# A change to a kernel

A Trainium2 kernel in raw Bass. Each change is traced through the code before it is run; then its result is given, and at the end why.

## The inputs

From the reference program:

~~~python
D_MODEL = 1024
BATCH = 1
SEQ = 512
DEPTH = 2
N_A_LAYERS = DEPTH // 2
N_B_LAYERS = DEPTH - N_A_LAYERS
LRU_WIDTH = D_MODEL * 3 // 2
LRU_BLOCKS = 16
LRU_BLOCK_W = LRU_WIDTH // LRU_BLOCKS
CONV_WIDTH = 4
LRU_C = 8.0
N_Q_HEADS = 16
N_KV_HEADS = 2
GROUP = N_Q_HEADS // N_KV_HEADS
HEAD_DIM = 64
ATT_WIDTH = N_Q_HEADS * HEAD_DIM
WINDOW = 128
BLOCK = 128
EPS = 1e-6
DEPTH_2 = 1
GRID_W = 64
A_HEADS = D_MODEL // (2 * HEAD_DIM)
A_KV_HEADS = A_HEADS // 4
A_WINDOW = 128
A_BLOCK = 128
B_HEADS = D_MODEL // (2 * HEAD_DIM)
B_KH_MAX = 8
B_KW = 16
D_FF = 4 * D_MODEL
A_WIDTH = A_HEADS * HEAD_DIM
A_KV_WIDTH = A_KV_HEADS * HEAD_DIM
B_WIDTH = B_HEADS * HEAD_DIM
IN_WIDTH = A_WIDTH + 2 * A_KV_WIDTH + 3 * B_WIDTH + 2 * D_MODEL
_drawn_inputs = setup_inputs
def setup_inputs(seed=0):
    out = dict(first_inputs(seed))
    for name, value in second_inputs(seed + 1).items():
        if name != "x":
            out[name + "_2"] = value
    return out
def setup_inputs(seed=0):
    import zlib
    import numpy as np
    out = dict(_drawn_inputs(seed))
    spreads = {}
    factors = {'a_norm_g': 5.0,
     'a_gate_r_b': 8.0,
     'a_gate_i_b': 8.0,
     'kv_norm_g': 8.0,
     'k_norm_g': 8.0,
     'b_norm_g': 8.0,
     'q_norm_g': 8.0,
     'sinks': 27.527,
     'norm_mix_2': 8.0,
     'b_gate_2': 200.0,
     'sink_2': 8.0,
     'rpb_2': 43.338,
     'norm_mlp_2': 25.368,
     'norm_final_2': 22.863}
    for name, (base, spread) in spreads.items():
        noise = np.random.default_rng([zlib.crc32(name.encode()), seed]).standard_normal(out[name].shape)
        drawn = base * np.exp(spread * noise) if base else spread * noise
        out[name] = __import__('jax').numpy.asarray(drawn.astype(out[name].dtype))
    for name, factor in factors.items():
        out[name] = (out[name] * factor).astype(out[name].dtype)
    return out
~~~

## The kernel

This version passes the check below. Parts that the changes do not touch are left out, as marked.

~~~python
import concourse.bass as bass
from concourse import mybir
from contextlib import ExitStack
import numpy as np
F = mybir.dt.float32
R = mybir.dt.float32r
ACT = mybir.ActivationFunctionType
ALU = mybir.AluOpType
S = 512
D = 1024
KD = 8
LW = 1536
NBLK = 4
UT = 8
# ... lines 15 to 21 stand in the diff
               ("br", 12), ("bi", 12), ("lam", 12), ("bg", 16), ("gq", 1), ("gk", 1), ("sinks", 16), ("sink2", 8)]:
    PAR[_n] = (PAR_N, PAR_N + _w)
    PAR_N += _w
CST = {}
CST_N = 0
for _n, _w in [("ones", 128), ("qs1", 8), ("qs2", 4), ("eps", 1), ("hind", 2), ("ident", 128), ("perm", 128), ("D1", 256),
               ("D2", 384)]:
    CST[_n] = (CST_N, CST_N + _w)
    CST_N += _w
SL1 = [2.0 ** (-0.5 * (h + 1)) for h in range(16)]
SL2 = [2.0 ** (-1.0 * (h + 1)) for h in range(8)]
HBR, HBI, P4, N4, HBG, NSK, NSK2, GQ8, TMP = 0, 12, 24, 36, 48, 64, 80, 88, 96
class Stream:
    def __init__(self, e):
        self.e, self.had = e, {}
    def wait_ge(self, sem, value):
        if self.had.get(id(sem), 0) < value:
            self.had[id(sem)] = value
            self.e.wait_ge(sem, value)
def merge(lanes):
    heads = []
    for n, lane in enumerate(lanes):
        tick = next(lane, None)
        if tick is not None:
            heads.append((tick, n, lane))
    while heads:
        first = min(heads, key=lambda h: (h[0], h[1]))
        heads.remove(first)
        tick = next(first[2], None)
        if tick is not None:
            heads.append((max(tick, first[0]), first[1], first[2]))
class Chunks:
# ... lines 54 to 59 stand in the diff
        self.bank[name], self.before[name], self.user[b] = b, self.user.get(b), name
    def run(self, name, k0, k1, k):
        for i in range(k0, k1):
# ... lines 63 to 74 stand in the diff
        for name in names:
            self.run(name, 0, ks, k)
        for name in names:
            self.run(name, ks, k, k)
    def one(self, name, k):
        self.take(name)
        self.run(name, 0, k, k)
    def seq(self, names, k, head, ks):
        self.group(names[:head], k, ks)
        for name in names[head:]:
            self.one(name, k)
def gemm_plan():
    ch = Chunks()
    for g in range(4):
        if g == 0:
            for c in range(3):
                ch.take(("conv", c))
            for i in range(0, KD, 2):
                for c in range(3):
                    ch.run(("conv", c), i, i + 2, KD)
        else:
            for c in range(3 * g, 3 * g + 3):
# ... lines 97 to 106 stand in the diff
    for c in range(1, 4):
        ch.one(("bq", c), KD)
    ch.one(("kv", 1), KD)
    ch.ring = 2
    for c in range(4, 16):
        ch.one(("bq", c), KD)
    ch.ring = 3
    ch.group([("wb", j) for j in range(3)], KD, 4)
    ch.ring = 7
    for j in range(3, KD):
        ch.one(("wb", j), KD)
    ch.ring = 3
    ch.group([("z", 4), ("z", 5)], KD, 7)
    for c in (0, 1, 2, 3, 10, 11, 12, 13):
        ch.one(("z", c), KD)
    for c in range(4):
        ch.one(("z", 14 + c), KD)
        if c:
            ch.take(("vt", c - 1))
    ch.one(("z", 6), KD)
    ch.take(("vt", 3))
    for c in (7, 8, 9):
        ch.one(("z", c), KD)
    for j in range(KD):
        ch.one(("z", 18 + j), KD)
        ch.one(("pa", j), 4)
    ch.one(("z", 26), KD)
    ch.one(("z", 27), KD)
    ch.ring = 7
    for j in range(KD):
        ch.one(("pb", j), 4)
        if j < 6:
            ch.one(("z", 28 + j), KD)
# ... lines 140 to 144 left out
def build(nc, xT, wst, par, cst, sel, nbias, out):
    ctx = ExitStack()
    with ctx:
# ... lines 148 to 153 left out
        ch = gemm_plan()
        n_tiles = len(ch.tiles)
        assert n_tiles == wst.shape[0] * UT, (n_tiles, wst.shape)
        end = ch.end
        xt = sb("xt", [128, KD, S])
        raw_t = sb("raw", [128, NRAW, UT * 128])
        wh_t = sb("wh", [128, NHL, UT * 128], R)
        wl_t = sb("wl", [128, NHL, UT * 128], R)
# ... lines 162 to 171 left out
        bank = [ctx.enter_context(nc.psum_tensor(f"ps{i}", [128, 512], F))[:, :] for i in range(8)]
        SB, TB, PV, NB = (3, 4), (5, 6), 7, 7
        ph = ExitStack()
        xsh_t = sb("xsh", [128, 4, S], R, ph)
        xsl_t = sb("xsl", [128, 4, S], R, ph)
# ... lines 177 to 245 left out
        warm_done, tile_done, nb_done, n4_done = sem("warm_done"), sem("tile_done"), sem("nb_done"), sem("n4_done")
# ... lines 247 to 250 left out
        exp_lam, ci_done, xsh_done, th_done, gate_read, a_done, t_done, q2_done, c_done, yh_done = (
            sem(n) for n in ("exp_lam", "ci_done", "xsh_done", "th_done", "gate_read", "a_done", "t_done", "q2_done",
# ... lines 253 to 260 left out
        xsl_done, silu_done, ix_done, c2_done, scan_done, y_done = (
            sem(n) for n in ("xsl_done", "silu_done", "ix_done", "c2_done", "scan_done", "y_done"))
# ... lines 263 to 280 left out
        lo, hi = slice(0, 64), slice(64, 128)
        x_part = [0, 1, 2, 2, 3, 3, 4, 4]
        def blk(n):
            return slice(n * 128, n * 128 + 128)
        A_X = end["silu", 11] + 1
        A_END = end["wa", 7] + 1
        B_X = end["bq", 15] + 1
        B_END = end["wb", 7] + 1
        C_X = end["z", 33] + 1
        C_END = end["wc", 7] + 1
        STARTS = [0, A_END, B_END, C_END]
        DRV_ALL = 8
        ev_at, last = {}, 0.0
        for name in sorted(end, key=lambda n: end[n]):
            if name[0] not in ("gr", "gi"):
                last = max(end[name] + 1.2, last + 0.7, 20.8 if name[0] in ("conv", "silu") else 0.0)
                if name[0] == "conv" and name[1] > 1:
                    last = max(last, ev_at["conv", name[1] - 2] + 4.5)
# ... lines 299 to 301 left out
        def ev_no(name):
            return ch.frees[name][1]
        V_NO = {("v1",): 1, ("va",): 2, ("vt", 0): 3, ("vt", 1): 4, ("vt", 2): 5, ("vt", 3): 6}
        def wait_bank(q, name):
# ... lines 306 to 310 left out
            elif p[0] in ("gr", "gi"):
                q.wait_ge(gate_read, ch.frees[p][1])
            else:
                q.wait_ge(ev_done, ev_no(p))
        def unit_free(q, u):
            q.wait_ge(tile_done, UT * (u - NHL) + UT)
        def raw_there(q, u, half=1):
            if u or half:
                q.wait_ge(raw_in[u % NRAW], 16 * (u // NRAW + 1))
            else:
                q.wait_ge(raw_first, 16)
        D1, D2 = C_("D1"), C_("D2")
        jobs, t_no = [], 0
        for g in range(2):
            for n in range(NBLK):
                k0 = max(0, n - 1)
                for p in range(2):
                    jobs.append(dict(kind="s", g=g, n=n, p=p, k0=k0, nk=n + 1 - k0))
        for n in range(NBLK):
            k0, k1 = max(0, n - 1), min(NBLK, n + 2)
            for p in range(2):
                jobs.append(dict(kind="w", n=n, p=p, k0=k0, nk=k1 - k0))
        for h in range(8):
            jobs.append(dict(kind="n", h=h, p=h % 2, k0=0, nk=2))
        for m, job in enumerate(jobs):
# ... lines 336 to 342 stand in the diff
            for n in range(a, z + (2 if kind == "s" else 1)):
                sc = [("score", n, i) for i in range(4)] if n < z else []
                tu = [("turn", n - 1, kb) for kb in range(jobs[n - 1]["nk"])] if n > a and n - 1 < z else []
                pr = [("prod", n - 1, kb) for kb in range(jobs[n - 1]["nk"])] if n > a and n - 1 < z else []
                if kind == "s":
                    pr = [("prod", n - 2, kb) for kb in range(jobs[n - 2]["nk"])] if n - 2 >= a else []
                    for s in (pr[0:1], sc[0:2], pr[1:2], tu[0:1], sc[2:4], tu[1:2]):
                        todo.extend(s)
                    continue
                early = pr[0:1] if len(tu) > 3 else []
                todo.extend(sc[0:2] + tu[0:3] + early + tu[3:] + sc[2:] + [x for x in pr if x not in early])
            at = {}
            for what in todo:
                at[what] = tick
                tick += step
            return at
        step_at = {}
        for kind in SETS:
            step_at.update(plan_steps(kind))
        att_end = {k: max(t for w, t in step_at.items() if SETS[k][0] <= w[1] < SETS[k][1]) for k in SETS}
        def p_tile(m, i):
            ring = Pt1 if jobs[m]["kind"] == "s" else Pt2
# ... lines 365 to 373 left out
            if i < 3:
                return ap.rearrange("p (r c) -> p r c", r=8)[:, :, 8 + 16 * i:24 + 16 * i]
            return ap.rearrange("p (r s c) -> p r s c", r=8, s=8)[:, :, 0:8:7, :]
        def grid_inner(ap):
            return ap.rearrange("p (r c) -> p r c", r=8)[:, :, 8:56].rearrange("p r (b c) -> p b r c", b=3)
        def grid_keys(ap):
            return ap.rearrange("p (r b c) -> p b r c", r=8, b=4)
        def key_block(i, kb):
            return (i + kb) if i < 3 else 3 * kb
        def padded(v, n, g, p):
            a = 256 * n + 128 * g + 64 * (1 - p)
            return v[:, a:a + 128]
        def keys(job):
            return slice(job["k0"] * 128, (job["k0"] + job["nk"]) * 128)
        NORM_AT = [17.0, A_END + 7.0, B_END + 7.0, C_END + 7.0, 4000.0]
        X_AT = [-8.0, -5.0, 1.0, 1.5, 8.0, 8.5, 9.0, 9.5]
        SQ_AT = [-2.0, -1.0, 6.0, 7.0, 10.0, 11.0, 12.0, 13.0]
        LATE_U = {1: 4.0, 2: 11.5, 3: 16.0, 4: 20.5}
        HEAD_CHUNKS = [("kv", 0), ("bq", 0), ("bq", 1), ("bq", 2), ("bq", 3), ("bq", 4), ("bq", 5), ("bq", 6), ("bq", 7)]
        HEAD_U = [qu[0]] + [q1[:, c, :] for c in range(8)]
        def head_tick(i):
            return ev_at[HEAD_CHUNKS[i]]
# ... lines 396 to 402 stand in the diff
            g, m = c // 3, c % 3
            return ev_at["silu", c + 3] + 0.3 if g < 3 else root_tick(g) + 3.5 + 3.5 * m
        def y_tick(c):
            done = [step_at["prod", m, jobs[m]["nk"] - 1] for m in (7, 15)]
            return max(ev_at["bq", 8 + c] + 2.4, done[c // 4] + 1.4 + 1.1 * (c % 4))
        last_bank = [bank[n][:, 0:256] for n in (NB, (ch.bank["dn", 1, 7] + 1) % 7)]
        block = ctx.enter_context(nc.Block())
        @block.sync
        def _(e):
            q = Stream(e)
            def weights():
                for u in range(wst.shape[0]):
                    if u == 0:
                        yield -75
                        e.dma_start(raw_t[:, 0, 0:512], wst[0, :, 0:512]).then_inc(raw_first, 16)
                        yield -66
                        e.dma_start(raw_t[:, 0, 512:1024], wst[0, :, 512:1024]).then_inc(raw_in[0], 16)
                        continue
                    yield (-64, -60)[u - 1] if u < NRAW else 8.0 * u - 40.0
                    if u >= NRAW:
                        q.wait_ge(hi_done, u - NRAW + 2)
                        q.wait_ge(lo_done, u - NRAW + 2)
                    e.dma_start(raw_t[:, u % NRAW, :], wst[u, :, :]).then_inc(raw_in[u % NRAW], 16)
            def starts():
# ... lines 427 to 437 left out
                e.dma_start(cstt[:, a:], cst[:, a:]).then_inc(cst2_in, 16)
                yield end["wa", 0]
                q.wait_ge(yl_done, 12)
                e.dma_start(selt[:, :], sel).then_inc(sel_in, 16)
            def biases():
                for h in range(8):
                    yield end["z", 7] if h < 2 else step_at["score", 24 + h - 2, 3] + 1.0
                    if h >= 2:
                        q.wait_ge(bias_done, 4 * (24 + h - 2) + 4)
                    q.wait_ge(tile_done, B_END)
                    e.dma_start(bst[h % 2][:, :, :], nbias[h]).then_inc(bias_in[h % 2], 16)
            def stores():
                yield 5000
                for n, j in enumerate(range(NP, KD)):
                    q.wait_ge(fin_done, n + 1)
                    e.dma_start(out[:, j, :], ot[:, j, :]).then_inc(out_done, 16)
                q.wait_ge(out_done, 16 * KD)
            merge([weights(), starts(), biases(), stores()])
        @block.tensor
        def _(e):
            q = Stream(e)
            def x_ready(s, k):
# ... lines 460 to 475 stand in the diff
                    return yh_t[:, k, :], yl_t[:, k, :]
                if kind == "kv":
                    q.wait_ge(kvh_done, k + 1)
                    q.wait_ge(kvl_done, k + 1)
                    return y2h[:, k, :], y2l[:, k, :]
                if kind == "bq":
                    return x_ready(1, k)
                if kind == "wb":
                    q.wait_ge(y2h_done, k + 1)
                    q.wait_ge(y2l_done, k + 1)
                    return y2h[:, k, :], y2l[:, k, :]
                if kind == "z":
                    return x_ready(2, k)
                if kind == "pa":
                    q.wait_ge(o_done, 8 + 4)
                    q.wait_ge(ol_done, 4)
                    return yah[:, k, :], yal[:, k, :]
                if kind == "pb":
                    q.wait_ge(o_done, 8 + 4 + k + 1)
                    q.wait_ge(ol_done, 4 + k + 1)
                    return ybh[:, k, :], ybl[:, k, :]
                if kind == "wc":
                    q.wait_ge(mh_done, k + 1)
                    q.wait_ge(ml_done, k + 1)
                    return mh[:, k, :], ml[:, k, :]
                if kind == "up":
                    return x_ready(3, k)
                q.wait_ge(fh_done, 16 * name[1] + k + 1)
                q.wait_ge(fl_done, 16 * name[1] + k + 1)
                return fh[:, k, :], fl[:, k, :]
            def gemm():
                for t, (name, k, stop) in enumerate(ch.tiles):
                    yield float(t)
                    u, s = t // UT, t % UT
                    if k == 0:
                        wait_bank(q, name)
                        if name[0] == "wb" and ch.bank[name] == 2:
                            q.wait_ge(qn_done, 9)
                        if name[0] == "pb" and ch.bank[name] > 2:
                            q.wait_ge(ol_done, 8)
# ... lines 516 to 525 stand in the diff
            def norm(s, tick):
                yield tick
                parts = [ssq]
                q.wait_ge(cst_in, 16)
                if s == 0:
                    q.wait_ge(sum_done, 4)
                    q.wait_ge(odd_done, 3)
                    parts = [ssq, rstd]
                else:
                    q.wait_ge(sum_done, 4 + 8 * s)
                q.wait_ge(rstd_done, s)
                if s == 2:
                    q.wait_ge(o_done, 8)
                if s == 3:
                    q.wait_ge(ol_done, 8)
                for i, src in enumerate(parts):
                    done = e.matmul(bank[NB], C_("ones"), src, start=(i == 0), stop=(i == len(parts) - 1))
                done.then_inc(nb_done, 1)
            def last_norm():
                yield ev_at["dn", 1, 6] + 6.0
                q.wait_ge(sum_done, 35)
                q.wait_ge(rstd_done, 4)
                q.wait_ge(ev_done, ev_no(("dn", 1, 1)))
# ... lines 549 to 554 left out
            def warm_up():
                yield -60
                q.wait_ge(zero_in, 1)
                for i in range(3):
                    done = e.matmul(bank[6], ssq[:, 0:128], ssq, start=True, stop=True)
                done.then_inc(warm_done, 1)
            def head_sums():
                for i in range(9):
# ... lines 563 to 569 left out
                    for n in range(NBLK):
                        done = e.matmul(hb[:, 16 * n + 2 * j:16 * n + 2 * j + 2], sq[i % 2][:, blk(n)],
                                        cstt[:, a:a + 2], start=True, stop=True)
                    done.then_inc(hsum_done, 1)
            def head_spread(part_):
# ... lines 575 to 578 left out
                for n in range(NBLK):
                    done = e.transpose(hb[0:m, blk(n)], hs[:, n, 0:m], ident)
                done.then_inc(hturn_done, 1)
                q.wait_ge(sel_in, 16)
                for i in range(len(us)):
# ... lines 584 to 587 left out
                    e.matmul(hb, selt[:, blk(i)], qr, start=True, stop=True).then_inc(spread_done, 1)
# ... lines 589 to 596 left out
            def turn_v(name, src, tick, o):
# ... lines 598 to 601 left out
                for n in range(NBLK):
                    done = e.transpose(o[:, blk(n)], src[:, blk(n)], ident)
                done.then_inc(vturn_done, 1)
            def scores(kind):
                for m in range(*SETS[kind][:2]):
                    job = jobs[m]
                    for i in range(4):
# ... lines 609 to 612 left out
                        if kind == "s":
# ... lines 614 to 618 left out
                            e.matmul(o[:, 0:w], q1[:, 4 * g + i, blk(n)], ke[g][p][:, keys(job)], start=True,
                                     stop=True).then_inc(score_done, 1)
                        elif kind == "w":
# ... lines 622 to 626 left out
                            e.matmul(o[:, 0:w], qa[:, i, blk(n)], kea[:, 2 * (i // 2) + p, keys(job)], start=True,
                                     stop=True).then_inc(score_done, 1)
                        else:
# ... lines 630 to 639 left out
                            e.matmul(o[:, 0:256], qb[:, c, blk(i)], seen, start=True, stop=True).then_inc(score_done, 1)
            def turns(kind):
                for m in range(*SETS[kind][:2]):
                    job = jobs[m]
                    for kb in range(job["nk"]):
# ... lines 645 to 648 left out
                        for i in range(4):
                            q.wait_ge(nrm_done, 4 * m + i + 1)
                            done = e.transpose(bank[TB[t % 2]][:, blk(i)], p_tile(m, i)[0][:, blk(kb)], ident)
                        done.then_inc(turn_done, 1)
            def prods(kind):
                for m in range(*SETS[kind][:2]):
                    job = jobs[m]
                    p = job["p"]
                    r = (lo, hi)[p]
                    for kb in range(job["nk"]):
# ... lines 659 to 671 left out
                        if kind == "s":
                            g = job["g"]
                            done = e.matmul(bank[PV], padded(V1, job["k0"] + kb, g, p), src, start=first and p == 0, stop=final and p == 1)
                        elif kind == "w":
                            for g in range(2):
                                done = e.matmul(bank[PV][:, 256 * g:256 * g + 256], padded(Va, job["k0"] + kb, g, p),
                                                src[:, 256 * g:256 * g + 256], start=first and p == 0 and g == 0,
                                                stop=final and p == 1 and g == 1)
                        else:
                            h = job["h"]
                            for i in range(4):
                                done = e.matmul(grid_block(bank[PV][r, :], i), Vb[:, key_block(i, kb), 64 * h:64 * h + 64],
                                                src[:, blk(i)], start=first and i == 0, stop=final and i == 3)
                        done.then_inc(prod_done, 1)
# ... lines 686 to 690 left out
            for kind in SETS:
# ... lines 692 to 694 left out
        def _(e):
# ... lines 696 to 699 left out
            def weights_high():
                for i in range(2):
                    yield (-9.0, -4.0)[i]
                    raw_there(q, 0, i)
                    e.activation(wh_t[:, 0, 512 * i:512 * i + 512], raw_t[:, 0, 512 * i:512 * i + 512], ACT.Copy).then_inc(hi_done, 1)
                for u in range(1, n_tiles // UT):
# ... lines 706 to 708 left out
                    e.activation(wh_t[:, u % NHL, :], raw_t[:, u % NRAW, :], ACT.Copy).then_inc(hi_done, 1)
# ... lines 710 to 734 left out
            def last_root():
                for i in range(2):
# ... lines 737 to 739 left out
                    c = slice(256 * i, 256 * i + 256)
# ... lines 741 to 746 left out
            def conv(c):
                yield ev_at["conv", c] + 0.8
                q.wait_ge(ev_done, ev_no(("conv", c)))
                q.wait_ge(scan_done, c - 5)
                e.activation(xs[c % 6], ub[c % 2][:, 3:3 + S], ACT.Identity, scale=P_("cw", 36 + c),
                             bias=P_("cb", c)).then_inc(ci_done, 1)
                yield ev_at["conv", c] + 5.0
                q.wait_ge(conv_done[c % 2], 3 * (c // 2) + 3)
                if c >= 4:
                    q.wait_ge(tile_done, end["gi", 3 * ((c - 4) // 3) + 2] + 1)
                e.activation(xsh_t[:, c % 4, :], xs[c % 6], ACT.Copy).then_inc(xsh_done, 1)
# ... lines 758 to 762 left out
            def gate(c):
                yield gate_tick(c)
                q.wait_ge(drv_done, 24)
                q.wait_ge(tile_done, end["gr", c] + 1)
                q.wait_ge(a_done, c)
                q.wait_ge(t_done, c)
                e.activation(trr, bank[ch.bank["gr", c]], ACT.Tanh, scale=0.5, bias=drvc(HBR + c, HBR + c + 1)).then_inc(gate_read, 1)
                q.wait_ge(tile_done, end["gi", c] + 1)
                q.wait_ge(ix_done, c - 1)
                e.activation(tii[c % 2], bank[ch.bank["gi", c]], ACT.Tanh, scale=0.5,
# ... lines 773 to 793 left out
            def splits(s, j):
# ... lines 795 to 801 left out
                q.wait_ge(tile_done, (0, A_X, B_X, C_X)[s])
# ... lines 803 to 836 left out
            def copy_v(n, dst, src, tick):
                yield tick
                q.wait_ge(vturn_done, n)
                q.wait_ge(tile_done, A_END if n == 1 else B_END)
                if n < 3:
                    q.wait_ge(vz_done, n)
                    for g in range(2):
                        done = e.activation(dst[:, 0:1024].rearrange("p (n c) -> p n c", n=NBLK)[:, :, 128 * g + 64:128 * g + 128],
                                            src.rearrange("p (n c) -> p n c", n=NBLK)[:, :, 64 * g:64 * g + 64], ACT.Copy)
                        done.then_inc(vg_done if g == 0 else v_done, 1)
# ... lines 847 to 853 left out
            def y_high(c):
                yield y_tick(c) + 1.0
                q.wait_ge(y2_done, c + 1)
                q.wait_ge(tile_done, end["kv", 1] + 1)
                e.activation(y2h[:, c, :], sgt[:, c, :], ACT.Copy).then_inc(y2h_done, 1)
            def exps(kind):
                for m in range(*SETS[kind][:2]):
# ... lines 861 to 875 left out
            def turn_copies(kind):
                for m in range(*SETS[kind][:2]):
# ... lines 878 to 885 left out
            def outs():
                for m in range(1, 32, 2):
# ... lines 888 to 891 left out
                    if job["kind"] == "s":
                        g, n = job["g"], job["n"]
                        e.activation(q1[:, 4 * g:4 * g + 4, blk(n)], src, ACT.Copy).then_inc(o_done, 1)
                    elif job["kind"] == "w":
                        e.activation(yah[:, :, blk(job["n"])], src, ACT.Copy).then_inc(o_done, 1)
                    else:
                        e.activation(ybh[:, job["h"] // 2, :], bank[PV], ACT.Copy).then_inc(o_done, 1)
            def eighth():
                yield NORM_AT[2] + 8.0
                q.wait_ge(rstd_done, 3)
                q.wait_ge(tile_done, B_END)
# ... lines 903 to 918 left out
            def ups(hf, c):
# ... lines 920 to 925 left out
                q.wait_ge(tile_done, C_END)
                e.activation(f2[c % 2], rl[c % 2], ACT.Square).then_inc(fsq_done, 1)
                q.wait_ge(fsq_done, n + 1)
                if hf:
                    q.wait_ge(tile_done, end["dn", 0, 7] + 1)
                e.activation(fh[:, c, :], f2[c % 2], ACT.Copy).then_inc(fh_done, 1)
            def last_squares():
                for j in range(KD):
                    yield ev_at["dn", 1, j] + 0.5
                    q.wait_ge(sum_done, 27 + j if j < 2 else 28 + j - 1)
                    if j == KD - 1:
                        for i in range(2):
                            c = slice(256 * i, 256 * i + 256)
# ... lines 939 to 958 left out
            lanes += [lane(c) for c in range(12) for lane in (conv, silu, gate, scan)] + [roots(g) for g in range(4)]
            lanes += [splits(s, j) for s in (1, 2, 3) for j in range(KD)]
            lanes += [copy_v(1, V1, bank[TB[1]], ev_at["kv", 1] + 3.5), copy_v(2, Va, bank[TB[1]], ev_at["z", 5] + 3.2)]
            lanes += [copy_v(3 + c, Vb[:, :, blk(c)], bank[ch.bank["vt", c]], ev_at["z", 14 + c] + 3.0) for c in range(4)]
            lanes += [silu_b(c) for c in range(8)] + [y_high(c) for c in range(8)]
            lanes += [lane(kind) for kind in SETS for lane in (exps, turn_copies)]
# ... lines 965 to 967 left out
        def _(e):
            q = Stream(e)
            def weights_low():
                for i in range(2):
                    yield (-8.5, -3.5)[i]
                    q.wait_ge(hi_done, i + 1)
                    e.tensor_tensor(wl_t[:, 0, 512 * i:512 * i + 512], raw_t[:, 0, 512 * i:512 * i + 512],
                                    f32(wh_t[:, 0, 512 * i:512 * i + 512]), ALU.subtract).then_inc(lo_done, 1)
                for u in range(1, n_tiles // UT):
# ... lines 977 to 979 left out
                    e.tensor_tensor(wl_t[:, u % NHL, :], raw_t[:, u % NRAW, :], f32(wh_t[:, u % NHL, :]),
# ... lines 981 to 987 left out
            def first_sums():
                for n, k in enumerate((3, 5, 7)):
# ... lines 990 to 993 left out
            def derive():
                yield -3.0
                q.wait_ge(par_in, 16)
                for o, src in ((HBR, "br"), (HBI, "bi"), (HBG, "bg")):
# ... lines 998 to 1003 left out
                e.tensor_scalar(nl, P_("lam"), -1.0, None, ALU.mult, ALU.bypass).then_inc(drv_done, 1)
                q.wait_ge(drv_done, 6)
                e.tensor_tensor(e_, nl, P_("lam"), ALU.min).then_inc(drv_done, 1)
# ... lines 1007 to 1020 left out
                for n, c in enumerate((13, 11, 9, 7, 5, 3)):
# ... lines 1022 to 1033 left out
            def scaled(name, o, stage):
                q.wait_ge(tile_done, end[name] + 1)
                q.wait_ge(rstd_done, stage + 1)
                e.tensor_tensor(o, bank[ch.bank[name]], rstd, ALU.mult).then_inc(ev_done, 1)
            def conv(c):
                u, x_ = ub[c % 2], xs[c % 6]
                yield ev_at["conv", c]
                q.wait_ge(u0_done, 2)
                q.wait_ge(conv_done[c % 2], 3 * (c // 2))
                scaled(("conv", c), u[:, 3:3 + S], 0)
                for k in range(3):
                    yield ev_at["conv", c] + 2.0 + 1.1 * k
                    q.wait_ge(ci_done, c + 1)
                    q.wait_ge(conv_done[c % 2], 3 * (c // 2) + k)
                    q.wait_ge(ev_done, ev_no(("conv", c)))
                    e.scalar_tensor_tensor(x_, u[:, k:k + S], P_("cw", 12 * k + c), x_, ALU.mult, ALU.add).then_inc(conv_done[c % 2], 1)
                yield max(ev_at["conv", c] + 5.8, ev_at["conv", c + 1] + 0.3 if c % 3 < 2 else 0.0)
                q.wait_ge(xsh_done, c + 1)
                q.wait_ge(conv_done[c % 2], 3 * (c // 2) + 3)
                if c >= 4:
                    q.wait_ge(tile_done, end["gi", 3 * ((c - 4) // 3) + 2] + 1)
                e.tensor_tensor(xsl_t[:, c % 4, :], x_, f32(xsh_t[:, c % 4, :]), ALU.subtract).then_inc(xsl_done, 1)
# ... lines 1056 to 1064 left out
            def gate(c):
                yield gate_tick(c) + 2.0
                q.wait_ge(gate_read, 2 * c + 2)
                q.wait_ge(xsl_done, c + 1)
# ... lines 1069 to 1082 left out
            def add_x(name):
                j = name[-1]
                q.wait_ge(tile_done, end[name] + 1)
# ... lines 1086 to 1100 left out
            def heads():
                for i in range(9):
                    name = HEAD_CHUNKS[i]
                    yield ev_at[name]
                    q.wait_ge(tile_done, A_END)
                    scaled(name, HEAD_U[i], 1)
            def head_norm(part_):
# ... lines 1108 to 1112 left out
                for i, u in enumerate(us):
# ... lines 1114 to 1118 left out
                    if n == 0:
                        yield t0 + 7.6
                        q.wait_ge(qn_done, 1)
                        e.tensor_copy(ke[0][0][lo, :], u[lo, :]).then_inc(ke_done, 1)
                        e.tensor_copy(ke[1][1][hi, :], u[hi, :]).then_inc(ke_done, 1)
                        yield t0 + 9.5
                        q.wait_ge(perm_done, 1)
                        e.tensor_copy(ke[1][0][lo, :], bank[TB[0]][lo, :]).then_inc(ke_done, 1)
                        e.tensor_copy(ke[0][1][hi, :], bank[TB[0]][hi, :]).then_inc(ke_done, 1)
# ... lines 1128 to 1138 left out
            def y_mix(c):
# ... lines 1140 to 1146 left out
                q.wait_ge(tile_done, end["kv", 1] + 1)
                e.tensor_tensor(y2l[:, c, :], sgt[:, c, :], f32(y2h[:, c, :]), ALU.subtract).then_inc(y2l_done, 1)
            def biases(kind):
                for m in range(*SETS[kind][:2]):
                    job = jobs[m]
                    w = 128 * job["nk"]
                    for i in range(4):
# ... lines 1154 to 1183 left out
                        if i % 2:
                            pair = 2 * m + i // 2
                            rd = stat_(m, 3, i - 1, i + 1)
                            if kind == "n":
# ... lines 1188 to 1191 left out
                                continue
# ... lines 1193 to 1207 left out
            def turn_copies(kind):
                for m in range(*SETS[kind][:2]):
# ... lines 1210 to 1217 left out
            def key_a():
                yield ev_at["z", 4]
                q.wait_ge(tile_done, B_END)
# ... lines 1221 to 1224 left out
                e.tensor_copy(kea[lo, 0, :], gu_c[0][lo, :]).then_inc(ka_done, 1)
                e.tensor_copy(kea[hi, 3, :], gu_c[0][hi, :]).then_inc(ka_done, 1)
                yield ev_at["z", 4] + 3.5
                q.wait_ge(perm_done, 2)
                e.tensor_copy(kea[lo, 2, :], bank[TB[0]][lo, :]).then_inc(ka_done, 1)
                e.tensor_copy(kea[hi, 1, :], bank[TB[0]][hi, :]).then_inc(ka_done, 1)
# ... lines 1231 to 1233 left out
            def query_a():
                for c in range(4):
                    name = ("z", c)
                    yield ev_at[name]
                    q.wait_ge(tile_done, end[name] + 1)
                    e.scalar_tensor_tensor(qa[:, c, :], bank[ch.bank[name]], C_("qs2", c), rstd, ALU.mult, ALU.mult).then_inc(ev_done, 1)
            def key_b(c):
                name = ("z", 10 + c)
                yield ev_at[name]
                q.wait_ge(tile_done, end[name] + 1)
# ... lines 1244 to 1246 left out
                e.tensor_tensor(kb_t[lo, 2 * c, :].rearrange("p (b r c) -> p b r c", b=4, r=8), grid_keys(o)[lo], sc[lo],
                                ALU.mult).then_inc(kb_done, 1)
                e.tensor_tensor(kb_t[hi, 2 * c + 1, :].rearrange("p (b r c) -> p b r c", b=4, r=8), grid_keys(o)[hi], sc[hi],
                                ALU.mult).then_inc(ev_done, 1)
            def value_b(c):
# ... lines 1252 to 1254 left out
                q.wait_ge(tile_done, end[name] + 1)
                e.tensor_tensor(th_c[c % 2].rearrange("p (b r c) -> p b r c", b=4, r=8), grid_keys(bank[ch.bank[name]]),
                                grid_keys(rstd), ALU.mult).then_inc(ev_done, 1)
            def query_b(c):
                name = ("z", 6 + c)
                yield ev_at[name]
                q.wait_ge(tile_done, end[name] + 1)
# ... lines 1262 to 1267 left out
            def out_lows():
                for m in range(17, 32, 2):
# ... lines 1270 to 1272 left out
                    if job["kind"] == "w":
                        src = bank[PV].rearrange("p (c t) -> p c t", c=4)
                        e.tensor_tensor(yal[:, :, blk(job["n"])], src, f32(yah[:, :, blk(job["n"])]), ALU.subtract).then_inc(ol_done, 1)
# ... lines 1276 to 1290 left out
            def merge_a():
                for j in range(KD):
                    name = ("pa", j)
                    yield ev_at[name]
                    q.wait_ge(tile_done, end[name] + 1)
# ... lines 1296 to 1298 left out
            def merge_b():
                for j in range(KD):
                    name = ("pb", j)
                    yield ev_at[name]
                    q.wait_ge(tile_done, end[name] + 1)
# ... lines 1304 to 1313 left out
            def ups(hf, c):
# ... lines 1315 to 1317 left out
                q.wait_ge(tile_done, max(end[name] + 1, C_END))
# ... lines 1319 to 1323 left out
                if hf:
                    q.wait_ge(tile_done, end["dn", 0, 7] + 1)
                e.tensor_tensor(fl[:, c, :], f2[c % 2], f32(fh[:, c, :]), ALU.subtract).then_inc(fl_done, 1)
            def downs(hf, j):
# ... lines 1328 to 1330 left out
                if hf and j == KD - 1:
                    name = ("dn", 1, j)
                    q.wait_ge(tile_done, end[name] + 1)
                    for i, done in ((0, half_done), (1, ev_done)):
                        c = slice(256 * i, 256 * i + 256)
                        e.tensor_tensor(xt[:, j, c], bank[ch.bank[name]][:, c], xt[:, j, c], ALU.add).then_inc(done, 1)
                    return
                add_x(("dn", hf, j))
            def finals():
                for n, j in enumerate(range(NP, KD)):
# ... lines 1341 to 1346 left out
            lanes += [lane(c) for c in range(12) for lane in (conv, silu, gate, scan)]
            lanes += [residual(s, j) for s in (1, 2, 3) for j in range(KD)]
            lanes += [lane(c) for c in range(8) for lane in (silu_b, y_mix)]
            lanes += [lane(kind) for kind in SETS for lane in (biases, turn_copies)]
# ... lines 1351 to 1354 left out
        def _(e):
            q = Stream(e)
            def zeros():
                yield -50
                e.memset(ssq, 0.0).then_inc(zero_in, 1)
                for u in ub:
                    e.memset(u[:, 0:3], 0.0).then_inc(u0_done, 1)
                yield end["kv", 0]
                q.wait_ge(tile_done, A_END)
                q.wait_ge(sum_done, 12)
                for g in range(2):
                    for p in range(2):
                        q.wait_ge(zero_done, 2 * g + p)
                        e.memset(ke[g][p][64 * (1 - p):64 * (1 - p) + 64, :], 0.0).then_inc(zero_done, 1)
                q.wait_ge(zero_done, 4)
                e.memset(qr, 0.0).then_inc(zero_done, 1)
                q.wait_ge(zero_done, 5)
                e.memset(V1[:, :], 0.0).then_inc(vz_done, 1)
                yield B_END + 8.0
                q.wait_ge(tile_done, B_END)
                q.wait_ge(sum_done, 20)
                e.memset(Va[:, :], 0.0).then_inc(vz_done, 1)
                q.wait_ge(vz_done, 2)
                for i in range(4):
                    p = i % 2
                    q.wait_ge(zero_done, 5 + i)
                    e.memset(kea[64 * (1 - p):64 * (1 - p) + 64, i, :], 0.0).then_inc(zero_done, 1)
                for h in range(8):
                    p = h % 2
                    q.wait_ge(zero_done, 9 + h)
                    e.memset(kb_t[64 * (1 - p):64 * (1 - p) + 64, h, :], 0.0).then_inc(zero_done, 1)
# ... lines 1386 to 1417 left out
            def normals(kind):
                for m in range(*SETS[kind][:2]):
# ... lines 1420 to 1433 left out
            lanes = [zeros(), first_sums(), finals()] + [sums(s) for s in (1, 2, 3, 4)]
            lanes += [inputs(g) for g in range(4)] + [y_low(c) for c in range(12)] + [normals(kind) for kind in SETS]
            merge(lanes)
def constants():
    c = np.zeros((128, CST_N), np.float32)
    def put(n, v):
        c[:, CST[n][0]:CST[n][1]] = v
    i = np.arange(128)
    put("ident", np.eye(128))
    put("ones", 1.0 / D)
    put("hind", (np.arange(2)[None, :] == i[:, None] // 64) / 64.0)
    put("perm", ((i[:, None] + 64) % 128 == i[None, :]))
    d = i[:, None] + 128 - np.arange(256)[None, :]
    put("D1", np.where((d >= 0) & (d < 128), -d, -BIG))
    d = np.abs(i[:, None] + 128 - np.arange(384)[None, :])
    put("D2", np.where(d <= 128, -d, -BIG))
    put("qs1", np.array([[0.125 / SL1[2 * k + p // 64] for k in range(8)] for p in range(128)]))
    put("qs2", np.array([[0.125 / SL2[2 * k + p // 64] for k in range(4)] for p in range(128)]))
    put("eps", 1e-6)
    return c
def tiles(w):
    k, m = w.shape
    return w.reshape(k // 128, 128, m // 128, 128).transpose(2, 0, 1, 3)
def weight_stream(a):
    order = []
    def add(t):
        order.extend(t.reshape(-1, 128, 128))
    def add_seq(t, head, ks):
        add(t[:head, :ks])
# ... lines 1463 to 1488 stand in the diff
    add(kv[1])
    add(bq[4:])
    add_seq(tiles(a["b_w_out"][0]), 3, 4)
    z = tiles(a["w_in_2"][0])
    add_seq(z[4:6], 2, 7)
    add(z[0:4])
    add(z[10:14])
    add(z[14:18])
    add(z[6:10])
    pa, pb = tiles(a["w_proj_a_2"][0]), tiles(a["w_proj_b_2"][0])
    for j in range(8):
        add(z[18 + j])
        add(pa[j])
    add(z[26:28])
    for j in range(8):
        add(pb[j])
        if j < 6:
            add(z[28 + j])
    add_seq(tiles(a["w_out_2"][0]), 4, 7)
    up, down = tiles(a["w_up_2"][0]), tiles(a["w_down_2"][0])
    for hf in range(2):
        add_seq(up[16 * hf:16 * hf + 16], 2, 7)
        add_seq(down[:, 16 * hf:16 * hf + 16], 4, 13)
    s = np.stack(order)
    return np.ascontiguousarray(s.reshape(-1, UT, 128, 128).transpose(0, 2, 1, 3).reshape(-1, 128, UT * 128))
def params(a):
    p = np.zeros((128, PAR_N), np.float32)
    def put(n, v):
        p[:, PAR[n][0]:PAR[n][1]] = v
    def cols(v):
        return v.reshape(-1, 128).T
    put("a_g", cols(a["a_norm_g"][0]))
    put("kv_g", cols(a["kv_norm_g"]))
    put("b_g", cols(a["b_norm_g"][0]))
# ... lines 1523 to 1533 stand in the diff
    put("sinks", a["sinks"][0][None, :])
    put("sink2", a["sink_2"][0][None, :])
    return p
def neighbour_bias(rpb):
    r, c = np.arange(128) // 16, np.arange(128) % 16
    e_r, e_c = np.arange(128) // 16, np.where(c < 8, c, 48 + c)
    key = np.arange(256)
    kr, kc, kb = key % 128 // 16, key % 16, key // 128
    full = np.full((8, 128, 2, 256), -BIG, np.float32)
    for n, (qr, qc, ck) in enumerate(((r, 8 + c, 16 * kb + kc), (e_r, e_c, 48 * kb + kc))):
        dr, dc = kr[None, :] - qr[:, None] + 7, ck[None, :] - qc[:, None] + 15
        first = np.clip(qc - 8, 0, 48)[:, None]
        seen = (ck[None, :] >= first) & (ck[None, :] < first + 16)
        full[:, :, n, :] = np.where(seen[None], rpb[:, dr, np.clip(dc, 0, 30)], full[:, :, n, :])
    return full
def kernel(**inputs):
    import concourse.bacc as bacc
    from concourse.bass_utils import run_bass_kernel_spmd as run
    a = {k: np.asarray(v) for k, v in inputs.items()}
    i = np.arange(128)
    arrays = {
        "xT": np.ascontiguousarray(a["x"][0].T.reshape(KD, 128, S).transpose(1, 0, 2)),
# ... lines 1556 to 1558 left out
        "sel": np.concatenate([i[:, None] == 2 * c + i[None, :] // 64 for c in range(5)], axis=1).astype(np.float32),
# ... lines 1560 to 1566 left out
    y = np.asarray(r.results[0]["outT"])
    return np.ascontiguousarray(y.transpose(1, 0, 2).reshape(D, S).T)[None]
~~~

## The check

Each version is built for the chip and then run in the instruction-level simulator with its race detector on. The run must end, and the outputs must be finite and agree with the reference within bounds. A version can fail by a data race, a semaphore race, a deadlock, NaN or inf, wrong values, a read of memory that it has not written, or a refusal by the build. The simulator fills memory that was never written with NaN and refuses most reads of bytes that still belong to an earlier tile. The race detector takes semaphore waits and drains, with what follows from them, as order. Queue order serves between TensorE's matmuls and transposes, except in the row-tile case below; on another engine it does not order a compute instruction's write after an earlier compute instruction's read, whatever the distance. It also counts as data races, when nothing orders them, two engines on one PSUM bank and 32-partition quadrant, reads included; two matmuls from different row tiles of one tiling mode into one bank and quadrant; and two Pool instructions in which different Q7 cores both read or both write the same 16 partitions, the cores being counted from each operand's start partition. A wait on an engine's compute instruction covers its earlier compute instructions. Most reads of SBUF or PSUM bytes last written under another tensor's name are refused, padding included.

## Change 1, to the kernel above

~~~diff
--- before.py
+++ after.py
@@ -15,7 +15,8 @@
 NRAW = 3
 NHL = 4
 BIG = 1.0e30
-GATE_TILES = [(0, 0), (1, 0), (0, 1), (1, 1), (2, 1), (1, 2), (2, 2)]
+ORDER = (1, 0, 2)
+CHUNKS = [3 * g + m for g in range(4) for m in ORDER]
 PAR = {}
 PAR_N = 0
 for _n, _w in [("a_g", 8), ("kv_g", 8), ("b_g", 8), ("mix_g", 8), ("mlp_g", 8), ("fin_g", 8), ("cw", 48), ("cb", 12),
@@ -54,6 +55,7 @@
     def __init__(self):
         self.tiles, self.of, self.bank, self.frees, self.evicted, self.before = [], [], {}, {}, {}, {}
         self.end, self.ring, self.at, self.n_dve, self.n_act, self.user = {}, 7, 0, 0, 0, {}
+        self.at_over = {}
     def take(self, name):
         b = self.at % self.ring
         self.at = b + 1
@@ -63,12 +65,23 @@
             self.tiles.append((name, i, i == k - 1))
         if k1 == k:
             self.end[name] = len(self.tiles) - 1
-            if name[0] in ("gr", "gi"):
+            self.n_dve += 1
+            self.frees[name] = ("dve", self.n_dve)
+    def gates(self, g):
+        c = 3 * g
+        for own, over in (([("gr", c), ("gi", c)], 2), ([("gr", c + 1), ("gr", c + 2)], 0), ([], 3), ([("gi", c + 1), ("gi", c + 2)], 1)):
+            for name in own:
+                self.take(name)
+                self.tiles.append((name, 0, False))
+            if over == 2:
+                self.at_over[g] = len(self.tiles)
+            self.tiles.append((("over", g, over), 1, False))
+            for name in own or [("gr", c), ("gi", c)]:
+                self.end[name] = len(self.tiles) - 1
+        for m in range(c, c + 3):
+            for kind in ("gr", "gi"):
                 self.n_act += 1
-                self.frees[name] = ("act", self.n_act)
-            else:
-                self.n_dve += 1
-                self.frees[name] = ("dve", self.n_dve)
+                self.frees[kind, m] = ("act", self.n_act)
     def group(self, names, k, ks):
         for name in names:
             self.take(name)
@@ -97,10 +110,7 @@
                 ch.one(("conv", c), KD)
         for c in range(3 * g, 3 * g + 3):
             ch.one(("silu", c), KD)
-        for m in range(3):
-            n = sum(m_ == m for _, m_ in GATE_TILES)
-            ch.one(("gr", 3 * g + m), n)
-            ch.one(("gi", 3 * g + m), n)
+        ch.gates(g)
     ch.seq([("wa", j) for j in range(KD)], 12, 4, 9)
     ch.ring = 3
     ch.group([("kv", 0), ("bq", 0)], KD, 7)
@@ -336,7 +346,7 @@
             first = {"s": 0, "w": 16, "n": 24}[job["kind"]]
             job["no"], job["first"], job["t0"] = m, first, t_no
             t_no += job["nk"]
-        SETS = {"s": (0, 16, 406.0, 0.655), "w": (16, 24, 602.0, 1.22), "n": (24, 32, 697.0, 1.6)}
+        SETS = {"s": (0, 16, A_END + 62.0, 0.655), "w": (16, 24, B_END + 50.0, 1.22), "n": (24, 32, B_END + 145.0, 1.6)}
         def plan_steps(kind):
             a, z, tick, step = SETS[kind]
             todo = []
@@ -396,7 +406,7 @@
         HEADS = [(HEAD_U[0:5], bank[PV], 10, head_tick(4) + 5.0), (HEAD_U[5:9], bank[2], 8, head_tick(8) + 5.0)]
         SUMS = {1: "wa", 2: "wb", 3: "wc"}
         def gate_tick(c):
-            return end["gi", c] + 1.2
+            return end["gi", c] + 1.2 + 3.5 * (c % 3 > 1)
         def root_tick(g):
             return gate_tick(3 * g + 2) + 5.0
         def scan_tick(c):
@@ -460,16 +470,34 @@
                 q.wait_ge(xh_done, 8 * s + k + 1)
                 q.wait_ge(xl_done, 8 * s + k + 1)
                 return xgh[:, k, :], xgl[:, k, :]
+            def conv_there(c):
+                q.wait_ge(xsh_done, c + 1)
+                q.wait_ge(xsl_done, c + 1)
+                return xsh_t[:, c % 4, :], xsl_t[:, c % 4, :]
+            def gates_over(g, n, high, low):
+                c = 3 * g
+                if n < 2:
+                    kind = ("gr", "gi")[n]
+                    bits = [(lo, c, (kind, c + 1)), (hi, c, (kind, c + 2))]
+                else:
+                    names = [("gr", c), ("gi", c)]
+                    bits = [(slice(96, 128), c + 1, names[n - 2]), (slice(0, 32), c + 2, names[3 - n])]
+                if n == 3:
+                    q.wait_ge(tile_done, ch.at_over[g] + 1)
+                bits = [(rows, *conv_there(k), bank[ch.bank[name]]) for rows, k, name in bits]
+                for rows, a, b, o in bits:
+                    e.matmul(o, high[rows], a[rows], start=False, stop=False)
+                for rows, a, b, o in bits:
+                    e.matmul(o, high[rows], b[rows], start=False, stop=False)
+                for rows, a, b, o in bits:
+                    done = e.matmul(o, low[rows], a[rows], start=False, stop=(n != 2))
+                done.then_inc(tile_done, 1)
             def moving(name, k):
                 kind = name[0]
                 if kind in ("conv", "silu"):
                     return x_ready(0, k)
                 if kind in ("gr", "gi"):
-                    ks = [a for a, m in GATE_TILES if m == name[1] % 3]
-                    c = 3 * (name[1] // 3) + ks[k]
-                    q.wait_ge(xsh_done, c + 1)
-                    q.wait_ge(xsl_done, c + 1)
-                    return xsh_t[:, c % 4, :], xsl_t[:, c % 4, :]
+                    return conv_there(name[1])
                 if kind == "wa":
                     q.wait_ge(yh_done, k + 1)
                     q.wait_ge(yl_done, k + 1)
@@ -516,10 +544,13 @@
                     if s == 0 or t == 4:
                         q.wait_ge(hi_done, 1 if t == 0 else u + 2)
                         q.wait_ge(lo_done, 1 if t == 0 else u + 2)
+                    high = wh_t[:, u % NHL, blk(s)]
+                    low = wl_t[:, u % NHL, blk(s)]
+                    if name[0] == "over":
+                        gates_over(name[1], name[2], high, low)
+                        continue
                     a, b = moving(name, k)
                     o = bank[ch.bank[name]]
-                    high = wh_t[:, u % NHL, blk(s)]
-                    low = wl_t[:, u % NHL, blk(s)]
                     e.matmul(o, high, a, start=(k == 0), stop=False)
                     e.matmul(o, high, b, start=False, stop=False)
                     e.matmul(o, low, a, start=False, stop=stop).then_inc(tile_done, 1)
@@ -1463,26 +1494,33 @@
         add(t[:head, ks:])
         add(t[head:])
     win = tiles(a["a_w_in"][0])
-    gates = []
-    for n in ("a_gate_r_w", "a_gate_i_w"):
-        full = np.zeros((4, 384, 384), np.float32)
+    conv, gate = win[:12][CHUNKS], win[12:][CHUNKS]
+    full = np.zeros((2, 4, 384, 384), np.float32)
+    for n, name in enumerate(("a_gate_r_w", "a_gate_i_w")):
         for b in range(16):
-            j = b % 4
-            full[b // 4, 96 * j:96 * j + 96, 96 * j:96 * j + 96] = a[n][0, b]
-        gates.append(full)
+            j = slice(96 * (b % 4), 96 * (b % 4) + 96)
+            full[n, b // 4, j, j] = a[name][0, b]
     for g in range(4):
         if g == 0:
             for i in range(0, 8, 2):
-                add(win[:3, i:i + 2])
+                add(conv[:3, i:i + 2])
         else:
-            add(win[3 * g:3 * g + 3])
-        add(win[12 + 3 * g:12 + 3 * g + 3])
-        for m in range(3):
-            for gw in gates:
-                for k, m_ in GATE_TILES:
-                    if m_ == m:
-                        add(gw[g, 128 * k:128 * k + 128, 128 * m:128 * m + 128][None])
-    add_seq(tiles(a["a_w_out"][0]), 4, 9)
+            add(conv[3 * g:3 * g + 3])
+        add(gate[3 * g:3 * g + 3])
+        add(full[:, g, 128:256, 128:256])
+        over = np.zeros((2, 128, 128), np.float32)
+        for n in range(2):
+            over[n, 96:128] = full[n, g, 96:128, 128:256]
+            over[n, 0:32] = full[1 - n, g, 256:288, 128:256]
+        add(over[:1])
+        for n in range(2):
+            f = full[n, g]
+            add(f[None, 0:128, 0:128])
+            add(f[None, 256:384, 256:384])
+            add(np.concatenate([f[128:192, 0:128], f[192:256, 256:384]])[None])
+            if n == 0:
+                add(over[1:])
+    add_seq(tiles(a["a_w_out"][0])[:, CHUNKS], 4, 9)
     kv, bq = tiles(a["w_kv"]), tiles(a["b_w_in"][0])
     add_seq(np.stack([kv[0], bq[0]]), 2, 7)
     add(bq[1:4])
@@ -1523,11 +1561,11 @@
     put("mix_g", cols(a["norm_mix_2"][0]))
     put("mlp_g", cols(a["norm_mlp_2"][0]))
     put("fin_g", cols(a["norm_final_2"]))
-    put("cw", cols(a["a_conv_w"][0]))
-    put("cb", cols(a["a_conv_b"][0]))
-    put("br", cols(a["a_gate_r_b"][0]))
-    put("bi", cols(a["a_gate_i_b"][0]))
-    put("lam", cols(a["a_lambda"][0]))
+    put("cw", np.concatenate([cols(t)[:, CHUNKS] for t in a["a_conv_w"][0]], axis=1))
+    put("cb", cols(a["a_conv_b"][0])[:, CHUNKS])
+    put("br", cols(a["a_gate_r_b"][0])[:, CHUNKS])
+    put("bi", cols(a["a_gate_i_b"][0])[:, CHUNKS])
+    put("lam", cols(a["a_lambda"][0])[:, CHUNKS])
     put("bg", cols(a["b_gate_2"][0]))
     put("gq", np.concatenate([a["q_norm_g"][0]] * 2)[:, None])
     put("gk", np.concatenate([a["k_norm_g"]] * 2)[:, None])
~~~

### Trace

1. Hunks in order.
 - `GATE_TILES` becomes `ORDER`/`CHUNKS`.
 - `Chunks` gains `at_over` and `gates(g)`. `run` now gives every chunk a "dve" number, and gates get "act" numbers in `gates`.
 - `gemm_plan` calls `ch.gates(g)`.
 - `SETS` start ticks become relative to `A_END`/`B_END`.
 - `gate_tick` adds 3.5 for the third chunk of a group.
 - PE gains `conv_there` and `gates_over`, which issue matmuls on row slices into the gate banks and increment `tile_done`.
 - The gemm loop takes `high`/`low` earlier and branches on "over".
 - The host permutes `a_w_in`, gate tiles, `a_w_out`, `cw`, `cb`, `br`, `bi` and `lam`.

2. Do plan and weight stream agree in length and order? `gates(0)` appends gr0, gi0, over2, gr1, gr2, over0, over3, gi1, gi2, over1: 10 tiles, where 2*7 = 14 stood. The host adds `full[:, g, 128:256, 128:256]` (2), `over[:1]`, then for n=0 two diagonal tiles, the concatenation and `over[1:]`, then for n=1 two tiles and the concatenation: 10, in the same sequence. Four groups lose 16 tiles, which is two units of `UT` = 8, so the reshape and the assert on `wst.shape[0] * UT` hold.

3. Is the gate algebra right? Slot c holds physical chunk 1, c+1 chunk 0, c+2 chunk 2. The 96-blocks end at 96, 192, 288, 384.
 - Output chunk 1 needs its own rows, chunk 0 rows 96:128 and chunk 2 rows 0:32. Over2 does `(slice(96,128), c+1, names[0])` = gr and `(slice(0,32), c+2, names[1])` = gi. The host's `over[0]` has rows 96:128 from `full[0]` and 0:32 from `full[1]` rows 256:288. Over3 swaps: gi from 96:128, gr from 0:32, with `over[1]` swapped too.
 - Output chunk 0 needs chunk 1 rows 0:64, and output chunk 2 needs chunk 1 rows 64:128. Over0/over1 use `lo` and `hi` on slot c, and the concatenation is `f[128:192,0:128]` over `f[192:256,256:384]`.
 All terms appear once.

4. Do the other permutations agree? `win[:12][CHUNKS]` and `win[12:][CHUNKS]` permute output chunks, since `tiles` puts m first. `tiles(a_w_out)[:, CHUNKS]` permutes k, matching y. `cw` is read as `12 * k + c`, and the new concatenation gives 12 permuted columns per tap. `cb`, `br`, `bi` and `lam` follow. Consistent.

5. Is each tile counted once in `tile_done`? Ordinary tiles increment on the third matmul. Over tiles call `gates_over` and `continue`, and its last matmul does `done.then_inc(tile_done, 1)`. The unit waits `if s == 0 or t == 4` stand before the branch, so an over tile that begins a unit still waits for `hi_done`/`lo_done`.

6. Where do chunks end? For g=0 the tiles are 48 gr0, 49 gi0, 50 over2, 51, 52, 53 over0, 54 over3, 55, 56, 57 over1. `for name in own or [...]` rewrites gr0/gi0 to 54. gr1, gr2 end at 53 and gi1, gi2 at 57. ACT waits `end["gr", c] + 1` and `end["gi", c] + 1`, so it reads complete sums. Stop is False on own tiles and over2, and True on the final ones.

7. Row tiles into one bank: bank of gr0 (6) takes row tile 96 in over2 and row tile 0 in over3; bank of gi0 (0) takes the reverse. Is anything between them? `q.wait_ge(tile_done, ch.at_over[g] + 1)` with `at_over[0]` = 50 waits for 51, the increment of over2's last matmul, which covers the earlier ones. Could the Stream cache skip it? PE would need an earlier `tile_done` wait of a higher value, and none is printed. Inside over2 the two row tiles write different banks. Over0 writes gr1 (bank 1) from `lo` and gr2 (bank 2) from `hi`; over1 writes banks 3 and 4 likewise. Full-array matmuls precede in another tiling mode, so the one-mode conflict does not apply to them, and the Trainium skill says MATMULs start and complete in program order.

8. Are the operands legal? Starts 0, 64 and 96 with 64 or 32 rows lie on the 32-row strips; stationary and moving use the same rows; the output is one full bank of 512 fp32. Accumulation: each bank has one `start=True`, on the own tile at k=0, so no group clears another's bits.

9. Bank ring. Takes stay 12 per group, so later banks are unchanged. g0: conv 0-2, silu 3-5, gr0 6, gi0 0, gr1 1, gr2 2, gi1 3, gi2 4. g1: conv3 5, conv4 6 (after gr0), conv5 0 (after gi0), silu3 1 (gr1), silu4 2 (gr2), silu5 3 (gi1), gr3 4 (gi2). The act numbers run gr0 1, gi0 2, gr1 3, gi1 4, gr2 5, gi2 6, matching ACT's per-c order of `gate_read`. Last group: wa1 takes bank 0 after gr9, and wa4 takes bank 3 after gr11. No wait points forward.

10. `xsh_t`/`xsl_t` slots: conv(4) overwrites slot 0 after `end["gi", 2] + 1` = 58, after over1, the last reader of slot 0, and after gi1 and gi2, the last readers of slots 1 and 2. conv(3) uses slot 3, previously free. The reads at over2 wait for `xsh_done`/`xsl_done` c+3 through `conv_there`.

11. Could the new ticks invert ACT order? `gate_tick` for 0, 1, 2 is 55.2, 58.2, 61.7; root at 66.7. Old gaps were 6 and 4; new gaps are 3 and 3.5. gate(c+1) begins with waits `a_done, c+1` and `t_done, c+1`. If the step that raises them were placed more than 3 ticks after gate(c), and on ACT, the queue would lock. The rest of the gate lane is left out. DVE's part is at +2.0, and the added 3.5 suggests that the spacing was considered. Nothing printed shows an inversion.

12. Scans: `scan_tick(0)` = ev of silu3 + 0.3, near 90.5, after root 66.7. ACT conv(6) needs `scan_done` 1 around tick 125; conv(8) needs 3 around 141, while scan(2) is near 107. conv(9) needs 4 around 183, with scan(3) near 149. Forward order holds. Group 3: root 240.7, scans up to 251.2, and wa0 ends near 270.

13. `SETS`: old `A_END` = 4*62 + 96 = 344 and 344 + 62 = 406; old `B_END` = 344 + 208 = 552 and 552 + 50 = 602, + 145 = 697. The same relative schedule now shifts by 16 ticks. Absolute ticks in hidden lines cannot be judged.

14. Weighing: data, counts and bank orders close. The riskiest new access is over3 writing banks 6 and 0 from the opposite row tiles, closed by the `tile_done` wait on `at_over[g] + 1`. The remaining doubt is the tighter gate spacing on ACT, a possible deadlock in unseen lines. The forecast is a pass.

Verdict before the run: it passes the check (chance of passing: 77 in 100).

### Result

The version passed the check. It also gave the right result on a Trainium2 chip.

## Why change 1 passed

A near version failed with a data race:

~~~text
PsumBankConflict: PSUM bank conflict (core 0): PE WRITE(ps4) and the earlier PE WRITE(ps4) both use PSUM bank 4, partitions 0-31, and nothing orders them: the earlier instruction is PE instruction #185 and engine PE is only synchronized with PE instructions through #125. PSUM collision: two Tensor Engine matmuls from different row tiles (stationary operands at SBUF partitions 0 and 96, tiling mode 32x128) write the same PSUM bank quadrant (partitions 0-127 and 0-127) without ordering. The PE array runs different row tiles of one tiling mode concurrently; on trn2 this is NRT error 1004 (PSUM_COLLISION) at 4 or more fp32 columns per matmul and silently wrong sums at 1-2 columns.
[cut]
~~~

From that version to this one (the hunks that bear on the fault; 5 others are left out):

~~~diff
--- before.py
+++ after.py
@@ -56,4 +56,5 @@
         self.tiles, self.of, self.bank, self.frees, self.evicted, self.before = [], [], {}, {}, {}, {}
         self.end, self.ring, self.at, self.n_dve, self.n_act, self.user = {}, 7, 0, 0, 0, {}
+        self.at_over = {}
     def take(self, name):
         b = self.at % self.ring
@@ -69,11 +70,12 @@
     def gates(self, g):
         c = 3 * g
-        for n, names in enumerate(([("gr", c), ("gr", c + 1)], [("gi", c), ("gi", c + 1)], [("gr", c + 2), ("gi", c + 2)])):
-            for name in names:
+        for own, over in (([("gr", c), ("gi", c)], 2), ([("gr", c + 1), ("gr", c + 2)], 0), ([], 3), ([("gi", c + 1), ("gi", c + 2)], 1)):
+            for name in own:
                 self.take(name)
                 self.tiles.append((name, 0, False))
-            for half in range(2 if n == 2 else 1):
-                self.tiles.append((("over", g, n + half), 1, False))
-            for name in names:
+            if over == 2:
+                self.at_over[g] = len(self.tiles)
+            self.tiles.append((("over", g, over), 1, False))
+            for name in own or [("gr", c), ("gi", c)]:
                 self.end[name] = len(self.tiles) - 1
         for m in range(c, c + 3):
@@ -477,8 +479,10 @@
                 if n < 2:
                     kind = ("gr", "gi")[n]
-                    bits = [(lo, c + 2, (kind, c)), (hi, c + 2, (kind, c + 1))]
+                    bits = [(lo, c, (kind, c + 1)), (hi, c, (kind, c + 2))]
                 else:
-                    names = [("gr", c + 2), ("gi", c + 2)]
-                    bits = [(slice(96, 128), c, names[n - 2]), (slice(0, 32), c + 1, names[3 - n])]
+                    names = [("gr", c), ("gi", c)]
+                    bits = [(slice(96, 128), c + 1, names[n - 2]), (slice(0, 32), c + 2, names[3 - n])]
+                if n == 3:
+                    q.wait_ge(tile_done, ch.at_over[g] + 1)
                 bits = [(rows, *conv_there(k), bank[ch.bank[name]]) for rows, k, name in bits]
                 for rows, a, b, o in bits:
~~~

The delicate place is a gate bank that two row tiles add into. For g = 0, over2 writes bank 6 (gr0) from partition 96 and bank 0 (gi0) from partition 0, and over3 writes the same banks with the rows exchanged. The order comes from `q.wait_ge(tile_done, ch.at_over[g] + 1)`: `at_over[0]` is 50, so PE waits for 51, the increment on over2's last matmul.

The near version has no such wait. Its last gate pair is gr2 in bank 3 and gi2 in bank 4, and `for half in range(2 if n == 2 else 1)` puts over2 and over3 back to back. Over2 writes bank 4 from partition 0 and over3 from partition 96, which fits the message: ps4, stationary operands at 0 and 96, mode 32x128, PE synchronized only through #125. The later instruction's number is not printed, so over3 as its source is likely.

The deciding rule is in the message and the skill's PSUM page: TensorE queue order does not cover two row tiles of one tiling mode in one bank and quadrant. Moving gr1, gr2 and over0 between the two leaves other work before the wait. By itself that move gives no semaphore order; the move without the wait was not run.

The trace in hindsight. The forecast was right. Step 7 decided it: it named the exchanged row tiles in banks 6 and 0, computed `at_over[0]` = 50 and closed the pair with the wait for 51. Step 7 also assumed that no unprinted PE wait on `tile_done` is higher, since part of `wait_bank` is left out. Step 11 rested on left-out gate lines when it doubted the 3 and 3.5 tick gaps, and step 13 left the absolute ticks of hidden lines open. The pass shows that neither ends in a deadlock in this version.

To carry over. When a kernel splits a matmul into row slices that accumulate into a shared PSUM bank, list the row tile of every write to that bank and look for a semaphore wait between writes from different row tiles of one tiling mode.
